# A change to a kernel

A Trainium2 kernel in raw Bass. Each change is traced through the code before it is run; then its result is given, and at the end why.

## The inputs

From the reference program:

~~~python
D_MODEL = 1024
BATCH = 1
SEQ = 256
DEPTH = 2
CHUNK = 64
EPS = 1e-6
GMLP_BLOCK = 128
A_HEADS = 4
A_WIDTH = D_MODEL // 2
A_HEAD_DIM = A_WIDTH // A_HEADS
POOL_WINDOWS = (2, 4, 8, 16)
B_GROUPS = len(POOL_WINDOWS)
B_WIDTH = D_MODEL // 2
B_GROUP_DIM = B_WIDTH // B_GROUPS
AB_IN_WIDTH = 2 * A_WIDTH + B_WIDTH
AB_OUT_WIDTH = A_WIDTH + B_WIDTH
RWKV_HEAD_DIM = 64
RWKV_HEADS = D_MODEL // RWKV_HEAD_DIM
DECAY_RANK = max(32, round(1.8 * D_MODEL ** 0.5 / 32) * 32)
AAA_RANK = max(32, round(1.8 * D_MODEL ** 0.5 / 32) * 32)
MV_RANK = max(32, round(1.3 * D_MODEL ** 0.5 / 32) * 32)
GATE_RANK = max(32, round(0.6 * D_MODEL ** 0.8 / 32) * 32)
GN_EPS = 64e-5
FFN_HIDDEN = ((8 * D_MODEL // 3 + 255) // 256) * 256
N_EVEN = (DEPTH + 1) // 2
N_ODD = DEPTH // 2
DEPTH_2 = 1
CONV_DIM = 1024
CONV_KERNEL = 31
N_HEADS = 8
QK_NOPE_DIM = 128
QK_ROPE_DIM = 64
V_HEAD_DIM = 128
Q_LORA_RANK = 384
KV_LORA_RANK = 256
ROPE_THETA = 10000.0
Q_BLOCK = 128
N_BRANCHES = 2
def setup_inputs(seed=0):
    out = dict(first_inputs(seed))
    for name, value in second_inputs(seed + 1).items():
        if name != "x":
            out[name + "_2"] = value
    return out
def setup_inputs(seed=0):
    import zlib
    import numpy as np
    out = dict(_drawn_inputs(seed))
    spreads = {}
    factors = {'ffn_norm': 2.889,
     'final_norm': 2.98,
     'sgu_gain': 6.13,
     'rwkv_w1': 8.0,
     'rwkv_w2': 8.0,
     'rwkv_a0': 3.2,
     'rwkv_a1': 3.386,
     'rwkv_a2': 3.439,
     'rwkv_k_k': 3.658,
     'rwkv_ln_w': 3.125,
     'rwkv_ln_b': 6.662,
     'b_ada_2': 3.875,
     'g_pre_mix_2': 7.677,
     'g_post_mix_2': 28.172,
     'g_pre_mlp_2': 24.687,
     'g_post_mlp_2': 30.048,
     'conv_b_2': 64.0,
     'conv_norm_g_2': 44.976,
     'conv_norm_b_2': 200.0,
     'q_norm_g_2': 8.0,
     'kv_norm_g_2': 8.0}
    for name, (base, spread) in spreads.items():
        noise = np.random.default_rng([zlib.crc32(name.encode()), seed]).standard_normal(out[name].shape)
        drawn = base * np.exp(spread * noise) if base else spread * noise
        out[name] = __import__('jax').numpy.asarray(drawn.astype(out[name].dtype))
    for name, factor in factors.items():
        out[name] = (out[name] * factor).astype(out[name].dtype)
    return out
~~~

## The kernel

This version passes the check below. Parts that the changes do not touch are left out, as marked.

~~~python
from contextlib import ExitStack
import numpy as np
import concourse.bass as bass
from concourse import mybir
F32 = mybir.dt.float32
F32R = mybir.dt.float32r
I32 = mybir.dt.int32
ACT = mybir.ActivationFunctionType
ALU = mybir.AluOpType
AX_X = mybir.AxisListType.X
P = 128
D = 1024
SEQ = 256
NT = SEQ // P
# ... lines 15 to 31 left out
QL, KL = 384, 256
# ... lines 33 to 46 left out
MEPS = P
# ... lines 48 to 86 left out
SHARED = {
    "ff_act": (("ffn0.act", 22), ("ffn1.act", 22), ("mlp.act", 16)),
    "ff_mT": (("ffn0.mT", 11), ("ffn1.mT", 11), ("mlp.mT", 16)),
    "ff_h": (("ffn0.h", 11), ("ffn1.h", 11), ("mlp.h", 16)),
    "ff_gh": (("ffn0.gh", 11), ("ffn1.gh", 11), ("mlp.gh", 16)),
    "ff_gl": (("ffn0.gl", 11), ("ffn1.gl", 11), ("mlp.gl", 16)),
# ... lines 93 to 103 left out
    "pe_8": (("ffn0.T", 4), ("lq.T", 3)),
    "pe_9": (("mix1.T", 4), ("ro_T", 3)),
# ... lines 106 to 108 left out
    "pe_18": (("ffn0.out", 3), ("ffn1.out", 3), ("ukv.k", 1), ("out.t", 4), ("mlp.out", 3)),
# ... lines 110 to 114 left out
    "act_1": (("mix0.sq", 1), ("wkv.t4c", 4), ("gn_sq", 4), ("pre2.std", 2)),
    "act_2": (("mix0.std", 1), ("wkv.t8a", 4), ("gn_std", 4), ("pre2.xh", 4)),
    "act_3": (("mix0.xh", 8), ("wkv.r2a", 4), ("rw.xh", 4), ("post2.sq", 4)),
    "act_4": (("u_ready", 2), ("ffn1.sq", 1), ("post2.std", 2)),
    "act_5": (("v_ready", 2), ("wkv.r4a", 4), ("ffn1.std", 1)),
    "act_6": (("v_std", 1), ("ffn1.xh", 8)),
    "act_7": (("zb_ready", 2), ("wkv.done", 4), ("fin.sq", 2)),
# ... lines 122 to 128 stand in the diff
    "act_15": (("mix1.std", 2), ("u_put", 4)),
    "act_16": (("mix1.hA", 8), ("lat_std", 1)),
    "act_17": (("rk", 2), ("rank", 3), ("gatev", 8)),
    "act_18": (("sig", 4), ("lq.xh", 5)),
# ... lines 133 to 141 stand in the diff
    "act_28": (("wkv.x2c", 4), ("conv_pe", 1)),
    "act_29": (("wkv.gkvc", 4), ("csq", 2)),
    "act_30": (("wkv.x4c", 4), ("cv_std", 1)),
    "act_31": (("wkv.t2c", 4), ("cv_act", 8), ("post2.a", 2)),
    "act_32": (("wkv.r1c", 4), ("cv.xh", 2), ("pre2.hA", 8)),
    "act_33": (("wkv.mtc", 4), ("ym.xh", 4), ("post1.a", 2)),
    "act_34": (("wkv.hc", 4), ("post1.sq", 4)),
    "act_35": (("acc_zero", 3), ("post1.std", 2)),
    "act_36": (("gate_out", 4), ("pre2.sq", 2)),
    "dve_1": (("mix0.ss", 1), ("wkv.y8", 4), ("y_gated", 4), ("post2.add", 4)),
    "dve_2": (("mix0.rs", 1), ("wkv.y1", 4), ("rw.xl", 8)),
    "dve_3": (("cols", 1), ("mix1.add", 4)),
    "dve_4": (("wst", 1), ("ffn1.ss", 1)),
    "dve_5": (("mix0.xl", 8), ("ffn1.rs", 1)),
# ... lines 156 to 162 stand in the diff
    "dve_13": (("ffn0.rs", 1), ("pre.hT", 8)),
    "dve_14": (("ffn0.xl", 8), ("pre.xl", 8)),
# ... lines 165 to 173 stand in the diff
    "dve_24": (("scaled", 16),),
    "dve_25": (("wkv.bk", 4), ("at.p", 16)),
    "dve_26": (("wkv.gb", 4), ("at.xl", 8)),
    "dve_27": (("wkv.gk", 4), ("cv_c", 2)),
    "dve_28": (("wkv.x", 4), ("cv_ss", 1)),
    "dve_29": (("wkv.t1", 4), ("cv_n", 2)),
    "dve_30": (("wkv.y2", 4), ("yb", 4)),
# ... lines 181 to 197 left out
def B(name):
    return BASE.get(name, 0)
# ... lines 200 to 261 left out
def build(nc, A, masks_d, pool_d, out):
    plan = make_plan()
    ctx = ExitStack()
    with ctx:
# ... lines 266 to 268 left out
        def S(name):
            name = HOME.get(name, name)
            if name not in sems:
                sems[name] = ctx.enter_context(nc.semaphore(name.replace(".", "_")))
            return sems[name]
# ... lines 274 to 280 left out
        xh = sb("xh", [P, KT, SEQ], F32R)
# ... lines 282 to 284 left out
        wide = sb("wide", [P, 11 * 2048])
# ... lines 286 to 300 left out
        def W(i, off=0, n=2048):
            return wide[:, i * 2048 + off:i * 2048 + off + n]
# ... lines 303 to 305 left out
        eps = masks[:, MEPS:MEPS + 1]
# ... lines 307 to 321 left out
        NORMS = ("mix0", "ffn0", "mix1", "ffn1", "fin", "pre", "post1", "pre2", "post2")
        nss = {n: sm(2) for n in NORMS}
        nsd = {n: sm(2) for n in NORMS}
        nrs = {n: sm(2) for n in NORMS}
        vss, vsd, vrs = sm(2), sm(2), sm(2)
        qss, qsd, qrs = sm(4), sm(4), sm(4)
# ... lines 328 to 339 left out
        u_fin = W3(4, NT)
# ... lines 341 to 386 left out
        def _(sp):
            def load_block(name):
# ... lines 389 to 397 left out
                for src, dst in sources(name):
                    sp.dma_start(dst, src).then_inc(raw_loaded[s], 16)
# ... lines 400 to 451 left out
            def load_ffn(l):
                uses, _ = plan.at[f"ffn{l}"]
                gate, up, down = A["ffn_w_gate"][l], A["ffn_w_up"][l], A["ffn_w_down"][l]
                def load_gu(c):
                    n0 = c * FC if isinstance(c, int) else sp.snap(c * FC)
                    for k in range(2):
                        dst = raw[:, k, :].rearrange("p (a n) -> p a n", a=4)
# ... lines 459 to 580 left out
        def _(pe):
# ... lines 582 to 819 left out
            pooled = W3(2, 4, 0, 1024)
# ... lines 821 to 855 left out
            tile_transposes("mix1", 0)
            spin(7, 8)
            tile_transposes("mix1", 1)
# ... lines 859 to 1214 left out
                tile_transposes("pre", 0)
# ... lines 1216 to 1219 left out
                tile_transposes("pre", 1)
# ... lines 1221 to 1251 left out
            lat = W(3, 0, 2 * 704).rearrange("p (t n) -> p t n", t=NT)
# ... lines 1253 to 1376 left out
            sq = W3(5, KT)
# ... lines 1378 to 1432 left out
        def _(act):
            n_chain = [0]
            def link(ins):
                ins.then_inc(S("act_chain"), 1)
                n_chain[0] += 1
                act.wait_ge(S("act_chain"), B("act_chain") + n_chain[0])
# ... lines 1439 to 1465 left out
            def norm_hi(name, gain, base, dst=None, sem=".xh", kps=range(4)):
                for kp in kps:
                    act.wait_ge(S(name + ".T"), B(name + ".T") + kp + 1)
                    for j in range(2):
                        kt = 2 * kp + j
                        d = xh if dst is None else dst
                        act.activation(d[:, kt, :], ps[:, 4 + kp, j * SEQ:(j + 1) * SEQ], ACT.Identity,
                                       scale=col(gain, base + kt)).then_inc(S(name + sem), 1)
            def modulated(name, t, k, scale, shift, n):
                act.wait_ge(S(name + ".T"), B(name + ".T") + 2 * t + k + 1)
                for j in range(4):
                    kt = 4 * k + j
                    act.activation(hT_of[name][:, kt, t * P:(t + 1) * P], turned(name, t, k)[:, j, :], ACT.Identity,
                                   scale=scale[:, kt:kt + 1], bias=shift[:, kt:kt + 1]).then_inc(S(name + ".hA"), 1)
# ... lines 1480 to 1583 left out
            act.activation(wh[:, s0, D:2 * D], raw[:, s0, D:2 * D], ACT.Copy).then_inc(hi_ready[s0], 1)
# ... lines 1585 to 1589 left out
            act.wait_ge(S("mix0.rs"), B("mix0.rs") + 1)
# ... lines 1591 to 1593 left out
            for t in range(NT):
                act.activation(za[:, t, AW:D], ps[:, t, :], ACT.Gelu, scale=nrs["mix0"][:, t:t + 1]).then_inc(S("v_ready"), 1)
            split(("ab_in", 0, 0))
            act.wait_ge(S("v_ss"), B("v_ss") + 1)
            act.activation(vsd, vss, ACT.Sqrt).then_inc(S("v_std"), 1)
            split(("ab_in", 0, 1))
            used(act, ("ab_in", 2, 1))
            for t in range(NT):
                act.activation(zb[:, t, :], ps[:, 2 + t, :], ACT.Copy, scale=nrs["mix0"][:, t:t + 1]).then_inc(S("zb_ready"), 1)
            split(("ab_out", 1, 1), ("ab_out", 0, 1))
            used(act, ("ab_in", 0, 0))
            for b in range(2):
                act.wait_ge(S("yb_T"), B("yb_T") + b + 1)
                for j in range(2):
                    kt = 2 * b + j
                    act.activation(xh[:, kt, :], ps[:, 6 + b, j * SEQ:(j + 1) * SEQ], ACT.Identity,
                                   scale=col("pool_scale", kt)).then_inc(S("ab.yh"), 1)
            used(act, ("ab_in", 0, 1))
            for t in range(NT):
                act.activation(za[:, t, 0:AW], ps[:, t, :], ACT.Gelu, scale=nrs["mix0"][:, t:t + 1]).then_inc(S("u_ready"), 1)
# ... lines 1614 to 1625 left out
            act.wait_ge(S("ffn0.rs"), B("ffn0.rs") + 1)
# ... lines 1627 to 1640 left out
            for t in range(NT):
                act.wait_ge(S("ffn0.add"), B("ffn0.add") + 2 * (t + 1))
                row_square("mix1", h[:, t, :], t, W3(2, NT)[:, t, :])
                act.wait_ge(S("mix1.sq"), B("mix1.sq") + t + 1)
                act.activation(nsd["mix1"][:, t:t + 1], nss["mix1"][:, t:t + 1], ACT.Sqrt, bias=eps).then_inc(S("mix1.std"), 1)
            for t, k in ((0, 1), (1, 0)):
                act.wait_ge(S("mix1.T"), B("mix1.T") + 2 * t + k + 1)
                for j in range(4):
                    kt = 4 * k + j
                    act.activation(hT_of["mix1"][:, kt, t * P:(t + 1) * P], turned("mix1", t, k)[:, j, :], ACT.Identity,
                                   scale=col("mix_norm", KT + kt)).then_inc(S("mix1.hA"), 1)
# ... lines 1652 to 1657 left out
            def mix_hi(n, what, k):
                act.wait_ge(S("mixed"), B("mixed") + n + 1)
                if n:
                    used(act, ("krv"[n - 1], 1, k))
                act.activation(xh[:, 4 * k:4 * k + 4, :], mixes[what][:, 4 * k:4 * k + 4, :], ACT.Copy).then_inc(S("rkv.xh"), 1)
            def take(n, what, c):
                used(act, (what, c, 1))
                for t in range(NT):
                    act.activation(rkv[what][:, t, c * 512:(c + 1) * 512], ps[:, 2 * c + t, :], ACT.Copy).then_inc(S("rkv"), 1)
            def logistic(n, dst, name):
                for t in range(NT):
                    for c in range(2):
                        act.wait_ge(S("logit"), B("logit") + 4 * n + 2 * t + c + 1)
                        act.activation(dst[:, t, c * 512:(c + 1) * 512], ps[:, 4 + 2 * t + c, :], ACT.Sigmoid).then_inc(S(name), 1)
            mix_hi(0, "k", 0)
            mix_hi(0, "k", 1)
            for t in range(NT):
                act.wait_ge(S("rank_T"), B("rank_T") + t + 1)
                act.activation(rk[:, t, 0:P], ps[:, 2 * t, 0:P], ACT.Copy)
                act.activation(rk[:, t, P:288], ps[:, 2 * t + 1, 0:GRANK], ACT.Copy).then_inc(S("rk"), 1)
            act.wait_ge(S("rk_T"), B("rk_T") + 1)
            act.activation(lowr[0:RANK, 0:SEQ], ps[0:RANK, 4, 0:SEQ], ACT.Tanh).then_inc(S("rank"), 1)
            act.activation(lowr[0:RANK, SEQ:2 * SEQ], ps[0:RANK, 4, SEQ:2 * SEQ], ACT.Copy).then_inc(S("rank"), 1)
# ... lines 1681 to 1692 left out
            act.wait_ge(S("kk"), B("kk") + 1)
            act.wait_ge(S("mixed"), B("mixed") + 3)
            act.activation(W3(0, NT), W3(10, NT), ACT.Square).then_inc(S("kk_sq"), 1)
            split(("r", 1, 1))
            act.wait_ge(S("kk_ss"), B("kk_ss") + 1)
            act.activation(kss, kss, ACT.Sqrt).then_inc(S("kk_norm"), 1)
# ... lines 1699 to 1707 left out
            def decay_exps(n):
# ... lines 1709 to 1714 left out
                act.activation(W(buf, 512, 512), ps[:, 4 + n, :], ACT.Exp, scale=DECAY).then_inc(S("cum_read"), 1)
            decay_exps(0)
            decay_exps(1)
            for n in range(2 * NT):
                buf = DECAY_BUF[n % 2]
                act.wait_ge(S("cum_prev"), B("cum_prev") + n + 1)
                act.activation(W(buf, 1536, 512), W(buf, 1024, 512), ACT.Exp, scale=-DECAY).then_inc(S("exps"), 1)
# ... lines 1722 to 1727 left out
            act.activation(pc[:, 0:32], ps[:, 4, P - 2:P + 30], ACT.Exp, scale=-DECAY).then_inc(S("pc"), 1)
# ... lines 1729 to 1735 left out
            def out_of_two(sem, b, dst, done, n=512, at=0, before=None):
                def step(g):
# ... lines 1738 to 1740 left out
                    act.activation(tmps[g % 2][dst].rearrange("p (b n) -> p b n", b=2), ps[:, 4 * (g % 2) + b:4 * (g % 2) + b + 2, at:at + n],
                                   ACT.Copy).then_inc(S("wkv." + done), 1)
                return step
            def out_of_pair(sem, dst, done, before=None):
                def step(g):
# ... lines 1746 to 1748 left out
                    act.activation(tmps[g % 2][dst].rearrange("p (x b n) -> p b x n", x=2, b=2),
                                   banks(g, 0).rearrange("p b (x n) -> p b x n", x=2), ACT.Copy).then_inc(S("wkv." + done), 1)
                return step
            def out_of_one(sem, b, dst, done, n):
                def step(g):
                    act.wait_ge(S("wkv." + sem), B("wkv." + sem) + g + 1)
                    act.activation(tmps[g % 2][dst][:, 0:n], bank(g, b)[:, 0:n], ACT.Copy).then_inc(S("wkv." + done), 1)
                return step
            def gkv_out(g):
                act.wait_ge(S("wkv.gkv"), B("wkv.gkv") + g + 1)
                act.activation(tmps[g % 2]["ga"].rearrange("p (b j x c) -> p b j x c", b=2, j=4, x=2)[:, :, :, 0, :],
                               banks(g, 2, 256).rearrange("p b (j c) -> p b j c", j=4), ACT.Copy).then_inc(S("wkv.gkvc"), 1)
            def h_out(g):
                act.wait_ge(S("wkv.q"), B("wkv.q") + g + 1)
                act.wait_ge(S("wkv.eh"), B("wkv.eh") + g + 1)
                act.activation(W3(0, NT)[:, g % 2, HALF(g)].rearrange("p (b i c) -> p b i c", b=2, i=4),
                               banks(g, 0).rearrange("p b (i c) -> p b i c", i=4)[:, :, :, 0:64], ACT.Copy).then_inc(S("wkv.hc"), 1)
            def e_out(g):
                act.wait_ge(S("wkv.qT"), B("wkv.qT") + g + 1)
                act.activation(E2(wide, g % 2, 4 * (g // 2), 4), bank(g, 0), ACT.Copy).then_inc(S("wkv.done"), 1)
            y = W3(0, NT)
            def gate_out(hh, t):
                act.wait_ge(S("gate_T"), B("gate_T") + 2 * hh + t + 1)
                act.activation(GATE(xl_plain, hh, t), ps[:, 2 + 4 * t, :], ACT.Copy).then_inc(S("gate_out"), 1)
            def group_square(hh, t):
                o = slice(512 * hh, 512 * hh + 512)
                act.wait_ge(S("centred"), B("centred") + 2 * hh + t + 1)
                act.activation(W3(10, NT)[:, t, o], y[:, t, o], ACT.Square).then_inc(S("gn_sq"), 1)
            def group_std(hh, t):
                o = slice(t * RH + 8 * hh, t * RH + 8 * hh + 8)
                act.wait_ge(S("gn_var"), B("gn_var") + 2 * hh + t + 1)
                act.activation(gvar[:, o], gvar[:, o], ACT.Sqrt).then_inc(S("gn_std"), 1)
# ... lines 1781 to 1832 left out
            def zeros(i):
                act.activation(W3(i, 16), ident.unsqueeze(1).to_broadcast([P, 16, P]), ACT.Copy, scale=0.0).then_inc(S("acc_zero"), 1)
# ... lines 1835 to 1843 left out
            act.wait_ge(S("ffn1.rs"), B("ffn1.rs") + 1)
# ... lines 1845 to 1849 left out
            def second_glu_block():
# ... lines 1851 to 1854 left out
                act.activation(wh[:, s, 0:1024], raw[:, s, 0:1024], ACT.Copy).then_inc(S("glu.half"), 1)
                act.activation(wh[:, s, 1024:SLOT], raw[:, s, 1024:SLOT], ACT.Copy).then_inc(hi_ready[s], 1)
            ffn_loop("ffn1", u_, l_, (32, 32, 16), ACT.Silu, lambda: split(("glu", 0, 0)), second_glu_block, late_vectors)
            for t in range(NT):
                act.wait_ge(S("ffn1.add"), B("ffn1.add") + 2 * (t + 1))
                row_square("fin", h[:, t, :], t, W3(3, NT)[:, t, :])
                act.wait_ge(S("fin.sq"), B("fin.sq") + t + 1)
                act.activation(nsd["fin"][:, t:t + 1], nss["fin"][:, t:t + 1], ACT.Identity, bias=eps).then_inc(S("fin.std"), 1)
                act.wait_ge(S("fin.u"), B("fin.u") + 2 * (t + 1))
                row_square("pre", u_fin[:, t, :], t, W3(9, NT)[:, t, :])
                act.wait_ge(S("fin.std"), B("fin.std") + t + 1)
                act.wait_ge(S("pre.sq"), B("pre.sq") + t + 1)
                act.activation(nsd["pre"][:, t:t + 1], nsd["fin"][:, t:t + 1], ACT.Sqrt, scale=EPS, bias=nss["pre"][:, t:t + 1])\
                   .then_inc(S("pre.std"), 1)
# ... lines 1869 to 1875 left out
            act.activation(nss["fin"], nsd["fin"], ACT.Sqrt).then_inc(S("fin.root"), 1)
            split(("glu", 1, 0))
            act.activation(unused, eps, ACT.Sigmoid)
# ... lines 1879 to 1884 left out
            nxt = [("glu", 2, 0), ("glu", 2, 1), ("glu", 3, 0), ("glu", 3, 1), ("lat", 0, 0), ("lat", 0, 1), ("lat", 1, 0)]
            up_ = U_PAD(wide)
            def u_put(c):
                act.wait_ge(S("u_T"), B("u_T") + c + 1)
                act.activation(up_[:, 2 * c:2 * c + 2, CK - 1:CK - 1 + SEQ], ps[:, 4 + c, :].rearrange("p (a n) -> p a n", a=2),
                               ACT.Copy).then_inc(S("u_put"), 1)
            for c in range(4):
# ... lines 1892 to 1900 left out
                    u_put(c)
                if c == 0:
                    act.activation(unused, eps, ACT.Sigmoid)
            split(("lat", 1, 1))
            lat = W(3, 0, 2 * 704).rearrange("p (t n) -> p t n", t=NT)
            used(act, ("lat", 0, 1))
            for t in range(NT):
# ... lines 1908 to 1919 stand in the diff
                used(act, ("gate", c, 1))
                if c == 0:
                    act.wait_ge(S("gates"), B("gates") + 4)
                for t in range(NT):
# ... lines 1924 to 1929 stand in the diff
                        act.activation(latent(0, kt), ps[:, 4 + kt // 2, (kt % 2) * SEQ:(kt % 2 + 1) * SEQ], ACT.Identity,
                                       scale=col("q_norm_g_2", kt) if kt < 3 else col("kv_norm_g_2", kt - 3)).then_inc(S("lq.xh"), 1)
            split(("uq", 1), ("uq", 2))
            qn = W3(4, NH)
            kn = W3(9, NH)
            nxt = [[("uq", 3)], [("ukv", 0)], [("ukv", 1)], []]
            for j in range(4):
                used(act, ("uq", j))
                act.activation(qn[:, 2 * j:2 * j + 2, :], ps[:, j % 2, :].rearrange("p (a n) -> p a n", a=2), ACT.Copy).then_inc(S("qn"), 1)
                split(*nxt[j])
            qraw = W(8, 0, 2 * 9 * 64).rearrange("p (t n) -> p t n", t=NT)
            for t in range(NT):
                act.activation(qraw[:, t, 0:512], ps[:, 2 + t, :], ACT.Copy).then_inc(S("qraw"), 1)
            qr = W(1, 256, 5 * SEQ).rearrange("p (a n) -> p a n", a=5)
            diags = DIAGS(W)
            def diag_taps(i):
# ... lines 1946 to 1948 left out
                for d, (kt, k) in zip(diags[i % 2], batch):
                    c = CONVW + kt * CK + k
                    act.activation(d, ident, ACT.Copy, scale=cols[:, c:c + 1]).then_inc(S("diag"), 1)
            act.activation(unused, eps, ACT.Exp)
            split(("attn_out", 0, 0))
            for j in range(2):
# ... lines 1955 to 1958 left out
                for b in range(2):
                    act.activation(kn[:, 4 * j + 2 * b:4 * j + 2 * b + 2, :], ps[:, UKV_BANK[j] + b, :].rearrange("p (a n) -> p a n", a=2), ACT.Copy)\
                       .then_inc(S("kn"), 1)
                if j:
                    for b in range(3):
                        n = 2 if b < 2 else 1
                        act.wait_ge(S("ro_T"), B("ro_T") + b + 1)
                        act.activation(qr[:, 2 * b:2 * b + n, :], ps[:, 4 + b, 0:n * SEQ].rearrange("p (a n) -> p a n", a=n), ACT.Copy)\
                           .then_inc(S("ro_put"), 1)
# ... lines 1968 to 1972 left out
                for t in range(NT):
                    act.activation(vt[:, t, j * 512:(j + 1) * 512], ps[:, UKV_BANK[j] + 2 + t, :], ACT.Copy).then_inc(S("vt"), 1)
            pp = [W3(10, NT, 512 * b, 512) for b in range(2)]
            pT = [W(8, 1152 + b * 384, 384) for b in range(2)]
            def weights_T(i):
# ... lines 1978 to 1980 left out
                act.activation(pT[i % 2], ps[:, 2 + i % 2, 0:384], ACT.Copy).then_inc(S("at.pT"), 1)
            def out_hi(i):
                act.wait_ge(S("at.o"), B("at.o") + i + 1)
                act.activation(xh[:, i, :], ps[:, 4 + i % 2, 0:SEQ], ACT.Copy).then_inc(S("at.xh"), 1)
            def exps(i):
                b = i % 2
                act.wait_ge(S("at.sc"), B("at.sc") + 2 * (i + 1))
                for t in range(NT):
                    nk = P * (t + 1)
                    act.activation(pp[b][:, t, 0:nk], pp[b][:, t, 0:nk], ACT.Exp, scale=-1.0, bias=amax[:, 2 * b + t:2 * b + t + 1],
                                   accum_out=asum[:, 2 * b + t:2 * b + t + 1]).then_inc(S("at.e"), 1)
# ... lines 1992 to 2010 left out
            for kt in range(KT - CONV_PE, KT):
                act.activation(W3(2, KT)[:, kt, :], CONV_OUT(ps, kt), ACT.Identity, bias=col("conv_b_2", kt)).then_inc(S("conv_pe"), 1)
            split(("attn_out", 1, 1))
            cv = W3(2, KT)
            for k in range(2):
# ... lines 2016 to 2019 left out
                act.activation(W3(5, KT)[:, o, :], cv[:, o, :], ACT.Square).then_inc(S("csq"), 1)
            split(("conv_out", 0, 0))
            act.wait_ge(S("cv_ss"), B("cv_ss") + 1)
            act.activation(lowr[:, 256:512], lowr[:, 256:512], ACT.Sqrt).then_inc(S("cv_std"), 1)
            act.activation(unused, eps, ACT.Silu)
            split(("conv_out", 0, 1))
            for k in range(2):
# ... lines 2027 to 2033 left out
                act.activation(xh[:, o, :], cv[:, o, :], ACT.Copy).then_inc(S("cv.xh"), 1)
# ... lines 2035 to 2046 left out
            def post_square(t, c):
                act.wait_ge(S("out.t"), B("out.t") + 2 * t + c + 1)
                half_square("post1", t, c, nss["post1"][:, t:t + 1] if c else left[:, t:t + 1])
                act.wait_ge(S("post1.sq"), B("post1.sq") + 2 * t + c + 1)
                if c == 0:
                    act.activation(left_eps[:, t:t + 1], left[:, t:t + 1], ACT.Identity, bias=eps).then_inc(S("post1.a"), 1)
                else:
                    act.wait_ge(S("post1.a"), B("post1.a") + t + 1)
                    act.activation(nsd["post1"][:, t:t + 1], nss["post1"][:, t:t + 1], ACT.Sqrt, bias=left_eps[:, t:t + 1])\
                       .then_inc(S("post1.std"), 1)
            def row_std(t):
                act.wait_ge(S("post1.add"), B("post1.add") + 2 * (t + 1))
                row_square("pre2", h[:, t, :], t, W3(9, NT)[:, t, :])
                act.wait_ge(S("pre2.sq"), B("pre2.sq") + t + 1)
                act.activation(nsd["pre2"][:, t:t + 1], nss["pre2"][:, t:t + 1], ACT.Sqrt, bias=eps).then_inc(S("pre2.std"), 1)
# ... lines 2062 to 2076 left out
            for t in range(NT):
                for c in range(2):
# ... lines 2079 to 2083 left out
                    act.wait_ge(S("post2.sq"), B("post2.sq") + 2 * t + c + 1)
                    if c == 0:
                        act.activation(left_eps[:, 2 + t:3 + t], left[:, 2 + t:3 + t], ACT.Identity, bias=eps).then_inc(S("post2.a"), 1)
                act.wait_ge(S("post2.a"), B("post2.a") + t + 1)
                act.activation(nsd["post2"][:, t:t + 1], nss["post2"][:, t:t + 1], ACT.Sqrt, bias=left_eps[:, 2 + t:3 + t])\
                   .then_inc(S("post2.std"), 1)
        @block.vector
        def _(v):
            n_chain = [0]
            def link(ins):
                ins.then_inc(S("dve_chain"), 1)
                n_chain[0] += 1
                v.wait_ge(S("dve_chain"), B("dve_chain") + n_chain[0])
# ... lines 2097 to 2109 left out
            def mean_square(src, n, dst, junk):
                return v.tensor_tensor_reduce(out=junk, in0=src, in1=src, scale=1.0 / n, scalar=EPS, op0=ALU.mult, op1=ALU.add,
                                              accum_out=dst)
            def row_scales(name):
                v.tensor_tensor_reduce(out=hn[:, 0, :], in0=h[:, 0, :], in1=h[:, 0, :], scale=1.0 / D, scalar=0.0, op0=ALU.mult,
                                       op1=ALU.add, accum_out=nss[name][:, 0:1]).then_inc(S(name + ".ss"), 1)
                v.wait_ge(S(name + ".std"), B(name + ".std") + 1)
                v.reciprocal(nrs[name], nsd[name]).then_inc(S(name + ".rs"), 1)
            def norm_factors(name):
                v.tensor_tensor_reduce(out=hn[:, 0, :], in0=h[:, 0, :], in1=h[:, 0, :], scale=1.0 / D, scalar=0.0, op0=ALU.mult,
                                       op1=ALU.add, accum_out=nss[name][:, 0:1]).then_inc(S(name + ".ss"), 1)
                v.wait_ge(S(name + ".std"), B(name + ".std") + 1)
                link(v.reciprocal(nrs[name], nsd[name]))
            def norm(name):
                norm_factors(name)
                for t in range(NT):
                    v.tensor_scalar(hn[:, t, :], h[:, t, :], nrs[name][:, t:t + 1], None, ALU.mult).then_inc(S(name + ".hn"), 1)
# ... lines 2127 to 2133 left out
            def normed(name, t):
                v.wait_ge(S(name + ".std"), B(name + ".std") + t + 1)
                link(v.reciprocal(nrs[name][:, t:t + 1], nsd[name][:, t:t + 1]))
                for k in range(2):
                    src = (u_fin if name == "pre" else h)[:, t, k * 512:(k + 1) * 512]
                    v.tensor_scalar(hn[:, t, k * 512:(k + 1) * 512], src, nrs[name][:, t:t + 1], None, ALU.mult).then_inc(S(name + ".hn"), 1)
# ... lines 2140 to 2291 left out
                v.tensor_copy(W(2, b * 512, 512), ps[:, 6 + b, :]).then_inc(S("pooled"), 1)
# ... lines 2293 to 2326 left out
            def gained_turn(t, k):
                v.wait_ge(S("mix1.T"), B("mix1.T") + 2 * t + k + 1)
                for j in range(4):
                    kt = 4 * k + j
                    v.tensor_scalar(hT[:, kt, t * P:(t + 1) * P], turned("mix1", t, k)[:, j, :], col("mix_norm", KT + kt), None, ALU.mult)\
                     .then_inc(S("mix1.hT"), 1)
            def difference(t):
                v.wait_ge(S("mix1.hT"), B("mix1.hT") + 4 * (t + 1))
                v.wait_ge(S("mix1.hA"), B("mix1.hA") + 4 * (t + 1))
# ... lines 2336 to 2338 left out
                v.tensor_tensor(xx[:, :, a:b], hT[:, :, a - 1:b - 1], hT[:, :, a:b], ALU.subtract).then_inc(S("mix1.xx"), 1)
            for t, c in ((0, 0), (0, 1), (1, 0)):
                add_down("ffn0", u_, t, c)
            v.wait_ge(S("ffn0.add"), B("ffn0.add") + 2)
# ... lines 2343 to 2345 left out
            v.wait_ge(S("ffn0.add"), B("ffn0.add") + 4)
# ... lines 2347 to 2350 left out
            v.wait_ge(S("mix1.xx"), B("mix1.xx") + 2)
            def mix(i, dst):
# ... lines 2353 to 2355 left out
                m.then_inc(S("mixed"), 1)
# ... lines 2357 to 2372 left out
            r, k, vv, sig, rate, kk = W3(4, NT), W3(5, NT), W3(6, NT), W3(7, NT), W3(8, NT), W3(10, NT)
# ... lines 2374 to 2382 left out
            v.wait_ge(S("mixed"), B("mixed") + 3)
            v.tensor_tensor(kk, k, vec(9, 0), ALU.mult).then_inc(S("kk"), 1)
            split(("r", 1, 0))
            v.wait_ge(S("kk_sq"), B("kk_sq") + 1)
# ... lines 2387 to 2412 left out
            for t in range(NT):
                for c in range(2):
# ... lines 2415 to 2417 left out
                    v.wait_ge(S("cum_read"), B("cum_read") + n + 1)
# ... lines 2419 to 2426 left out
                    v.tensor_tensor(kk[:, t, o], kk[:, t, o], W(buf, 1536, 512), ALU.mult).then_inc(S("scaled"), 1)
# ... lines 2428 to 2465 left out
            def one_more(sem, b, dst, done):
# ... lines 2467 to 2472 left out
            def one_more_than(src, ready, dst, done, free=None):
                def step(g):
# ... lines 2475 to 2477 left out
                    v.tensor_tensor(eight(tmps[g % 2][dst]), eight(tmps[g % 2][src]), mask8("unit"), ALU.add).then_inc(S("wkv." + done), 1)
                return step
            def out_of_one(sem, b, dst, done, n):
                def step(g):
                    v.wait_ge(S("wkv." + sem), B("wkv." + sem) + g + 1)
                    v.tensor_copy(tmps[g % 2][dst][:, n:2 * n], bank(g, b)[:, 0:n]).then_inc(S("wkv." + done), 1)
# ... lines 2484 to 2489 left out
            def state_out(g):
# ... lines 2491 to 2496 left out
                v.tensor_tensor(WKV_F(W, t + 1)[:, o].rearrange("p (i c) -> p i c", i=4), bank(g, 3 - t)[:, 256:512].rearrange("p (i c) -> p i c", i=4),
                                unit.unsqueeze(1).to_broadcast([P, 4, CH]), ALU.add).then_inc(S("wkv.st"), 1)
# ... lines 2499 to 2609 left out
            add_linear("o", "mix1.add", 0)
            split_lo(0, plan.at["ffn1"][0][0])
            norm_lo("ffn1", "ffn_norm", KT, kps=(0, 1))
            add_linear("o", "mix1.add", 1)
            split_lo(1, plan.at["ffn1"][0][1])
            norm_lo("ffn1", "ffn_norm", KT, kps=(2, 3))
            v.wait_ge(S("mix1.add"), B("mix1.add") + 4)
            row_scales("ffn1")
            v.wait_ge(S("ffn1.rs"), B("ffn1.rs") + 1)
# ... lines 2619 to 2627 left out
            for t in range(NT):
                for c in range(2):
# ... lines 2630 to 2632 left out
                    v.tensor_tensor(u_fin[:, t, o], h[:, t, o], W(8, c * 512, 512), ALU.mult).then_inc(S("fin.u"), 1)
            v.wait_ge(S("fin.u"), B("fin.u") + 4)
# ... lines 2635 to 2638 left out
            v.tensor_copy(xh[:, 0:4, 0:P], hT_of["pre"][:, 0:4, 0:P]).then_inc(S("pre.xD"), 1)
# ... lines 2640 to 2645 left out
            v.wait_ge(hi_ready[s_], use_ + 1)
            v.tensor_tensor(wl[:, s_, 1024:SLOT], raw[:, s_, 1024:SLOT], f32(wh[:, s_, 1024:SLOT]), ALU.subtract).then_inc(lo_ready[s_], 1)
            modulation(1, 3, sc2, "g_pre_mlp_2")
            modulated("pre", 1, 1, sc1, modc)
            for k in range(2):
                v.wait_ge(S("pre.xh"), B("pre.xh") + 2 + k)
                modulated_lo("pre", 1, k)
# ... lines 2653 to 2661 stand in the diff
            taps = [(kt, k) for tiles in CONV_DVE for k in range(CK) for kt in tiles]
            step_of = {tap: n + 1 for n, tap in enumerate(taps)}
            def conv(n):
                for _ in range(min(n, len(taps))):
                    kt, k = taps.pop(0)
                    w = cols[:, CONVW + kt * CK + k:CONVW + kt * CK + k + 1]
                    src = upad[:, kt, k:k + SEQ]
                    if k == 0:
                        v.wait_ge(S("u_put"), B("u_put") + kt // 2 + 1)
                        m = v.tensor_scalar(cv[:, kt, :], src, w, col("conv_b_2", kt), ALU.mult, ALU.add)
                    else:
                        v.wait_ge(S("conv_step"), B("conv_step") + step_of[kt, k - 1])
                        m = v.scalar_tensor_tensor(out=cv[:, kt, :], in0=src, scalar=w, in1=cv[:, kt, :], op0=ALU.mult, op1=ALU.add)
                    m.then_inc(S("conv_step"), 1)
            def gain_rows():
                v.wait_ge(S("gates_T"), B("gates_T") + 1)
                v.wait_ge(S("post_vec"), B("post_vec") + 32)
                for n, dst in enumerate((gb1, gb2)):
                    for b in range(2):
                        o = slice(b * 512, (b + 1) * 512)
                        v.tensor_tensor(dst[:, o], ps[:, 4 + 2 * n + b, :], W(6, n * D + b * 512, 512), ALU.mult).then_inc(S("gates"), 1)
            split(("glu", 1, 1))
            def angles():
                v.wait_ge(S("pos"), B("pos") + 16)
                link(v.tensor_copy(posf, posi[:, :]))
# ... lines 2687 to 2691 left out
                link(m)
                link(v.tensor_scalar(turns, ang, float(1 / (2 * np.pi)), 12582912.0, ALU.mult, ALU.add))
                link(v.tensor_scalar(turns, turns, 12582912.0, None, ALU.subtract))
                for part in (6.28125, 0.0019340515136718750, float(2 * np.pi - 6.28125 - 0.0019340515136718750)):
                    link(v.scalar_tensor_tensor(out=ang, in0=turns, scalar=-part, in1=ang, op0=ALU.mult, op1=ALU.add))
                link(v.tensor_scalar(lowr[:, 0:64], ang, -3.1415925, 3.1415925, ALU.max, ALU.min))
                link(v.scalar_tensor_tensor(out=ang, in0=lowr[:, 0:64], scalar=-1.0, in1=lowr[:, 0:64], op0=ALU.mult, op1=ALU.max))
                v.tensor_scalar(lowr[:, 64:128], ang, -1.0, float(np.pi / 2), ALU.mult, ALU.add).then_inc(S("angle"), 1)
            nxt = [("glu", 2, 0), ("glu", 2, 1), ("glu", 3, 0), ("glu", 3, 1), ("lat", 0, 0), ("lat", 0, 1), ("lat", 1, 0)]
            for c in range(4):
# ... lines 2702 to 2705 left out
                if c:
                    conv(3)
                else:
                    angles()
                for n, name in enumerate(nxt[max(2 * c - 1, 0):2 * c + 1]):
# ... lines 2711 to 2713 left out
                    if c:
                        conv(5 if c == 3 else 6 + n)
                if c == 0:
                    conv(10)
            split(("lat", 1, 1))
            conv(5)
            split(("gate", 0, 0))
# ... lines 2721 to 2738 stand in the diff
                conv(7)
            split(("gate", 3, 1), ("uq", 0))
            for b in range(3):
                v.wait_ge(S("lq.xh"), B("lq.xh") + min(2 * b + 2, 5))
                for kt in range(2 * b, min(2 * b + 2, 5)):
                    v.scalar_tensor_tensor(out=latent(1, kt), in0=ps[:, 4 + b, (kt % 2) * SEQ:(kt % 2 + 1) * SEQ],
                                           scalar=col("q_norm_g_2", kt) if kt < 3 else col("kv_norm_g_2", kt - 3), in1=f32(latent(0, kt)),
                                           op0=ALU.mult, op1=ALU.subtract).then_inc(S("lq.xl"), 1)
            conv(14)
            for name, n in [(("uq", 1), 7), (("uq", 2), 7), (("uq", 3), 9), (("ukv", 0), 9), (("ukv", 1), 0)]:
                split(name)
                conv(n)
            qraw = W(8, 0, 2 * 9 * 64).rearrange("p (t n) -> p t n", t=NT)
            ro = W(3, 0, 1280).rearrange("p (t n) -> p t n", t=NT)
            v.wait_ge(S("qraw"), B("qraw") + 2)
            v.wait_ge(S("lq.T"), B("lq.T") + 3)
            for t in range(NT):
                m = v.tensor_copy(qraw[:, t, 512:576], lat[:, t, QL + KL:704])
            link(m)
            v.wait_ge(S("sincos"), B("sincos") + 1)
            ropet = W(10, 0, 2 * 288)
            for t in range(NT):
                src = qraw[:, t, :].rearrange("p (h x c) -> p h x c", x=2, c=32)
                dst = ro[:, t, 0:576].rearrange("p (h x c) -> p h x c", x=2, c=32)
                sn = lowr[:, t * 32:(t + 1) * 32].unsqueeze(1).to_broadcast([P, 9, 32])
                cs = lowr[:, 64 + t * 32:64 + (t + 1) * 32].unsqueeze(1).to_broadcast([P, 9, 32])
                ta = ropet[:, 0:288].rearrange("p (h c) -> p h c", c=32)
                tb = ropet[:, 288:576].rearrange("p (h c) -> p h c", c=32)
                v.tensor_tensor(dst[:, :, 0, :], src[:, :, 0, :], cs, ALU.mult)
                v.tensor_tensor(dst[:, :, 1, :], src[:, :, 1, :], cs, ALU.mult)
                v.tensor_tensor(ta, src[:, :, 1, :], sn, ALU.mult)
                link(v.tensor_tensor(tb, src[:, :, 0, :], sn, ALU.mult))
                v.tensor_tensor(dst[:, :, 0, :], dst[:, :, 0, :], ta, ALU.subtract)
# ... lines 2772 to 2778 stand in the diff
                b = i % 2
                v.wait_ge(S("at.e"), B("at.e") + 2 * (i + 1))
                link(v.reciprocal(arec[:, 2 * b:2 * b + 2], asum[:, 2 * b:2 * b + 2]))
                for t in range(NT):
                    nk = P * (t + 1)
                    v.tensor_scalar(pp[b][:, t, 0:nk], pp[b][:, t, 0:nk], arec[:, 2 * b + t:2 * b + t + 1], None, ALU.mult)\
# ... lines 2785 to 2788 left out
            def scored(i):
# ... lines 2790 to 2793 left out
                for t in range(NT):
                    nk = P * (t + 1)
                    v.tensor_tensor_reduce(out=pp[b][:, t, 0:nk], in0=ps[:, b, t * SEQ:t * SEQ + nk], in1=causal[t], scale=-SCALE, scalar=3e38,
                                           op0=ALU.add, op1=ALU.min, accum_out=amax[:, 2 * b + t:2 * b + t + 1]).then_inc(S("at.sc"), 1)
            for i in range(0, NH, 2):
                scored(i)
                conv(3)
                finish(i)
                conv(1)
# ... lines 2803 to 2805 left out
                conv(2)
                finish(i + 1)
                conv(1)
# ... lines 2809 to 2812 left out
                conv(5)
            out_lo(NH - 2)
            conv(2)
            out_lo(NH - 1)
            conv(len(taps))
            sq = W3(5, KT)
            def tile_sum(first):
                for n in (4, 2, 1):
                    src = cv if n == 4 and first else sq
# ... lines 2822 to 2881 left out
            def added(name, t, n):
                v.wait_ge(S(name + ".std"), B(name + ".std") + t + 1)
# ... lines 2884 to 2892 left out
            v.wait_ge(S("fin.h"), B("fin.h") + 2)
            def gained_part(t, c):
                v.wait_ge(S("out.t"), B("out.t") + 2 * t + c + 1)
                v.wait_ge(S("post1.sq"), B("post1.sq") + 2 * t + c + 1)
# ... lines 2897 to 2921 left out
            for t in range(NT):
                for c in range(2):
# ... lines 2924 to 2927 left out
                    v.wait_ge(S("post2.sq"), B("post2.sq") + 2 * t + c + 1)
# ... lines 2929 to 2977 left out
def E2(wide, t, i, n=1):
# ... lines 2979 to 3032 left out
~~~

## The check

Each version is built for the chip and then run in the instruction-level simulator with its race detector on. The run must end, and the outputs must be finite and agree with the reference within bounds. A version can fail by a data race, a semaphore race, a deadlock, NaN or inf, wrong values, a read of memory that it has not written, or a refusal by the build. The simulator fills memory that was never written with NaN and refuses most reads of bytes that still belong to an earlier tile. The race detector takes semaphore waits and drains, with what follows from them, as order. Queue order serves between TensorE's matmuls and transposes, except in the row-tile case below; on another engine it does not order a compute instruction's write after an earlier compute instruction's read, whatever the distance. It also counts as data races, when nothing orders them, two engines on one PSUM bank and 32-partition quadrant, reads included; two matmuls from different row tiles of one tiling mode into one bank and quadrant; and two Pool instructions in which different Q7 cores both read or both write the same 16 partitions, the cores being counted from each operand's start partition. A wait on an engine's compute instruction covers its earlier compute instructions. Most reads of SBUF or PSUM bytes last written under another tensor's name are refused, padding included.

## Change 1, to the kernel above

~~~diff
--- before.py
+++ after.py
@@ -122,7 +122,7 @@
     "act_8": (("ab.yh", 4), ("fin.std", 2)),
     "act_9": (("ab.xh", 2), ("pre.sq", 2), ("fin.root", 1)),
     "act_10": (("in0.hi", 1), ("ffn0.sq", 1), ("pre.std", 2)),
-    "act_11": (("ffn0.std", 1), ("pre.xh", 3)),
+    "act_11": (("ffn0.std", 1), ("pre.xh", 3), ("fin.h", 2)),
     "act_12": (("ffn0.xh", 8), ("pre.hA", 8), ("sincos", 1)),
     "act_13": (("c_act", 1), ("rw_mu", 1), ("glu.half", 1), ("glu_s", 8)),
     "act_14": (("mix1.sq", 2), ("lat", 4)),
@@ -133,9 +133,9 @@
     "act_19": (("rate", 4), ("qn", 4)),
     "act_20": (("rkv.xh", 6), ("vt", 4)),
     "act_21": (("rkv", 12), ("at.pT", 8)),
-    "act_22": (("kk_sq", 1), ("qraw", 2)),
+    "act_22": (("kk_sq", 1), ("lat_n", 4), ("qraw", 2)),
     "act_23": (("kk_norm", 1), ("kn", 4)),
-    "act_24": (("cum_read", 4), ("ro_put", 3)),
+    "act_24": (("cum_read", 4), ("lat_ss", 4), ("ro_put", 3)),
     "act_25": (("exps", 4), ("diag", 31)),
     "act_26": (("pc", 1), ("at.e", 16)),
     "act_27": (("wkv.ar", 4), ("at.xh", 8)),
@@ -156,7 +156,7 @@
     "dve_6": (("v_ss", 1), ("ffn1.xl", 8)),
     "dve_7": (("v_normed", 2), ("ffn1.add", 4)),
     "dve_8": (("ya", 8), ("pre.xD", 1)),
-    "dve_9": (("pooled", 2), ("wkv.st", 4), ("fin.h", 2)),
+    "dve_9": (("pooled", 2), ("wkv.st", 4)),
     "dve_10": (("ab.xl", 8), ("fin.u", 4)),
     "dve_11": (("mix0.add", 4), ("pre.hn", 4)),
     "dve_12": (("in0.lo", 1), ("ffn0.ss", 1), ("mix1.xx", 2), ("modc", 2)),
@@ -165,9 +165,9 @@
     "dve_15": (("ffn0.add", 4), ("angle", 1)),
     "dve_16": (("mix1.hT", 8), ("glu", 8)),
     "dve_17": (("mix1.hn", 4), ("gates", 4)),
-    "dve_18": (("mixed", 3), ("lat_ss", 1)),
+    "dve_18": (("mixed", 3), ("fin.rs", 1), ("lat_rs", 1)),
     "dve_19": (("rkv.xl", 24), ("lq.xl", 5)),
-    "dve_20": (("kk", 1), ("lat_n", 4)),
+    "dve_20": (("kk", 1),),
     "dve_21": (("kk_ss", 1), ("conv_step", 217)),
     "dve_22": (("bonus", 1), ("roped", 2)),
     "dve_23": (("cum_prev", 4), ("at.sc", 16)),
@@ -1908,12 +1908,25 @@
                 act.activation(lat[:, t, 0:QL], ps[:, t, 0:QL], ACT.Copy).then_inc(S("lat"), 1)
             u_put(3)
             split(("gate", 0, 0), ("gate", 0, 1))
+            def latent_square(t, o, n, dst):
+                act.activation(W(5, t * D + o, n), lat[:, t, o:o + n], ACT.Square, scale=n ** -0.5, accum_out=qss[:, dst:dst + 1])\
+                   .then_inc(S("lat_ss"), 1)
+            act.wait_ge(S("lat"), B("lat") + 2)
+            for t in range(NT):
+                latent_square(t, 0, QL, t)
             used(act, ("lat", 1, 1))
             for t in range(NT):
                 act.activation(lat[:, t, QL:704], ps[:, 2 + t, 0:KL + ROPE], ACT.Copy).then_inc(S("lat"), 1)
+            act.wait_ge(S("lat"), B("lat") + 4)
+            for t in range(NT):
+                latent_square(t, QL, KL, 2 + t)
+            act.wait_ge(S("lat_ss"), B("lat_ss") + 4)
+            act.activation(qsd, qss, ACT.Sqrt, bias=eps).then_inc(S("lat_std"), 1)
             split(("gate", 1, 0))
-            act.wait_ge(S("lat_ss"), B("lat_ss") + 1)
-            act.activation(qsd, qss, ACT.Sqrt).then_inc(S("lat_std"), 1)
+            act.wait_ge(S("lat_rs"), B("lat_rs") + 1)
+            for t in range(NT):
+                act.activation(lat[:, t, 0:QL], lat[:, t, 0:QL], ACT.Copy, scale=qrs[:, t:t + 1]).then_inc(S("lat_n"), 1)
+                act.activation(lat[:, t, QL:QL + KL], lat[:, t, QL:QL + KL], ACT.Copy, scale=qrs[:, 2 + t:3 + t]).then_inc(S("lat_n"), 1)
             gates = wide[:, 6 * 2048:8 * 2048].rearrange("p (t n) -> p t n", t=NT)
             nxt = [[("gate", 1, 1), ("gate", 2, 0)], [("gate", 2, 1), ("gate", 3, 0)], [("gate", 3, 1), ("uq", 0)], [("uq", 1), ("uq", 2)]]
             for c in range(4):
@@ -1924,6 +1937,10 @@
                     act.activation(gates[:, t, c * 512:(c + 1) * 512], ps[:, 2 * (c % 2) + t, :], ACT.Sigmoid).then_inc(S("gatev"), 1)
                 if c < 3:
                     split(*nxt[c])
+                if c == 1:
+                    act.wait_ge(S("fin.rs"), B("fin.rs") + 1)
+                    for t in range(NT):
+                        act.activation(h[:, t, :], u_fin[:, t, :], ACT.Copy, scale=nrs["fin"][:, t:t + 1]).then_inc(S("fin.h"), 1)
                 if c == 2:
                     for kt in range(5):
                         act.wait_ge(S("lq.T"), B("lq.T") + kt // 2 + 1)
@@ -2653,9 +2670,7 @@
             split(("glu", 1, 0))
             v.memset(upad[:, :, 0:CK - 1], 0.0)
             v.wait_ge(S("fin.root"), B("fin.root") + 1)
-            link(v.reciprocal(nrs["fin"], nss["fin"]))
-            for t in range(NT):
-                v.tensor_scalar(h[:, t, :], u_fin[:, t, :], nrs["fin"][:, t:t + 1], None, ALU.mult).then_inc(S("fin.h"), 1)
+            v.reciprocal(nrs["fin"], nss["fin"]).then_inc(S("fin.rs"), 1)
             ub = lowr[:, 512:1024].rearrange("p (t n) -> p t n", t=NT)
             gb1, gb2 = GB1(W), side
             cv = W3(2, KT)
@@ -2721,18 +2736,11 @@
             conv(5)
             split(("gate", 0, 1))
             lat = W(3, 0, 2 * 704).rearrange("p (t n) -> p t n", t=NT)
-            v.wait_ge(S("lat"), B("lat") + 4)
-            for t in range(NT):
-                mean_square(lat[:, t, 0:QL], QL, qss[:, t:t + 1], W(5, t * D, QL))
-                m = mean_square(lat[:, t, QL:QL + KL], KL, qss[:, 2 + t:3 + t], W(5, t * D + 512, KL))
-            m.then_inc(S("lat_ss"), 1)
-            conv(4)
+            conv(5)
+            v.wait_ge(S("lat_std"), B("lat_std") + 1)
+            v.reciprocal(qrs, qsd).then_inc(S("lat_rs"), 1)
             split(("gate", 1, 0))
-            v.wait_ge(S("lat_std"), B("lat_std") + 1)
-            link(v.reciprocal(qrs, qsd))
-            for t in range(NT):
-                v.tensor_scalar(lat[:, t, 0:QL], lat[:, t, 0:QL], qrs[:, t:t + 1], None, ALU.mult).then_inc(S("lat_n"), 1)
-                v.tensor_scalar(lat[:, t, QL:QL + KL], lat[:, t, QL:QL + KL], qrs[:, 2 + t:3 + t], None, ALU.mult).then_inc(S("lat_n"), 1)
+            conv(8)
             conv(8)
             for name in [("gate", 1, 1), ("gate", 2, 0), ("gate", 2, 1), ("gate", 3, 0)]:
                 split(name)
@@ -2772,7 +2780,7 @@
                 link(v.tensor_tensor(dst[:, :, 1, :], dst[:, :, 1, :], tb, ALU.add))
                 v.tensor_copy(ro[:, t, 576:640], ro[:, t, 512:576]).then_inc(S("roped"), 1)
             split(("attn_out", 0, 0))
-            conv(16)
+            conv(7)
             pp = [W3(10, NT, 512 * b, 512) for b in range(2)]
             causal = [masks[:, MI["causal"] - P * t:MI["causal"] + P] for t in range(NT)]
             def finish(i):
~~~

### Trace

1. The diff in order.
- SHARED rows: `fin.h` moves from dve_9 to act_11. `lat_n` (4) moves from dve_20 to act_22. `lat_ss` moves from dve_18 (1) to act_24 (4). dve_18 gains `fin.rs` and `lat_rs`.
- ACT before the gates: four `latent_square` calls write W(5) and `qss`. The Sqrt gains `bias=eps`. Four in-place scalings of `lat` read `qrs`.
- ACT gate loop at c == 1: two Copies take `u_fin` to `h`, scaled by `nrs["fin"]`.
- DVE: the `fin` reciprocal now increments `fin.rs`, and the `h` products are gone. The latent means and scalings are gone, and `qrs` increments `lat_rs`.
- Conv counts: 4 to 5, one added conv(8), and 16 to 7.

2. Semaphore order inside the shared homes.
- act_11: ffn0.std 1, pre.xh 3, fin.h 2, so the fin.h base is 4 and DVE waits for 6. pre.xh belongs to the `pre` phase and fin.h to the gate loop, both on ACT in that order.
- act_22: kk_sq 1, then lat_n to 5, then qraw to 7. ACT issues kk_sq, the scalings, then `qraw`.
- act_24: cum_read to 4, lat_ss to 8, ro_put to 11, issued in that order.
- dve_18: mixed to 3, fin.rs to 4, lat_rs to 5. DVE does `mixed` in the RWKV part, then the fin reciprocal, then the latent one.
- Each of these homes keeps one incrementing engine, and the Trainium skill (PSUM page) calls the ScalarE and VectorE queues strict FIFO. No wait can be met by a foreign increment.

3. Do the increment counts match? `latent_square` runs for dst 0, 1, then 2, 3: four, against `B("lat_ss") + 4`. The scalings give two per t, four `lat_n`. The `h` copies give two. `fin.rs` and `lat_rs` give one each. The counts agree.

The two `link` calls that vanish lower `n_chain`, and each wait follows the Python counter, so it stays consistent. Whether `dve_chain` precedes another name in a shared row is in left-out lines.

4. Are `lat` reads on ACT after its own writes ordered? The first two squares read lat[:, t, 0:384] after `act.wait_ge(S("lat"), B("lat") + 2)`, and the last two read 384:640 after `+ 4`. The copies into 384:704 do not touch 0:384, which the first squares may still be reading. The in-place scalings write 0:640 after the squares read it. ACT's queue does not order that, but `act.wait_ge(S("lat_ss"), B("lat_ss") + 4)` stands in between and covers all four.

5. The arithmetic. Before: sum(x*x)/n plus EPS as the seed, then Sqrt. Now: Square with scale n**-0.5 gives x*x/n, accumulated by `accum_out`, then Sqrt with `bias=eps`. The `pre2.std` line uses `bias=eps` in the same role on a mean square. Columns: q in 0 and 1, kv in 2 and 3. The scalings read `qrs[:, t:t+1]` and `qrs[:, 2 + t:3 + t]`, which match. Copy with a [P,1] scale appears in `zb_ready` too, and every operand is SBUF fp32.

6. Junk output W(5, t*D + o, n): t = 0 covers 0..384 and 384..640; t = 1 covers 1024..1408 and 1408..1664. All are inside W(5) and disjoint. The old junk was 0..384 and 512..768, so 384..512 is newly touched, as is 1408..1536.

Could DVE or PE still be using W(5)? `u_put(3)` comes just before and waits for `u_T`, whose transposes read the last glu products, so earlier DVE work is behind it. After that DVE shows only splits and `conv` on cv, which is W3(2, KT). The later W(5) user printed is `csq`/`sq`, long afterwards. GB1(W) is not printed, but a buffer kept in W(5) would be wiped by `sq`, so its place there is unlikely.

7. `qss`, `qsd`, `qrs`. ACT writes qsd after the lat_ss wait. DVE waits `lat_std` + 1 before the reciprocal, and ACT waits `lat_rs` + 1 before reading qrs. Each hand-off has its wait.

8. Can ACT and DVE block each other here? ACT: split gate 0 0 and 0 1, squares, used lat 1 1, copies, Sqrt, split gate 1 0, wait lat_rs. DVE: split lat 1 1, conv, split gate 0 0, conv, split gate 0 1, conv(5), wait lat_std, reciprocal, split gate 1 0. PE's lat 1 1 needs DVE's lo half of it, which is issued before any of these waits. ACT's Sqrt precedes its gate 1 0 split and needs nothing from DVE's later code. No cycle shows.

9. The DVE wait `lat` + 4 is gone. What does DVE still read of `lat`? `v.tensor_copy(qraw[:, t, 512:576], lat[:, t, QL + KL:704])` stands behind `v.wait_ge(S("qraw"), B("qraw") + 2)`, an ACT instruction later than the lat copies and scalings. The overwrite by `ro` (W(3) 0..1280) is covered for ACT by the same wait and for PE's transposes by `lq.T` + 3. PE's own wait on `lat_n` is left out; it resolves through HOME with an unchanged count of 4.

10. `h` and `u_fin`. ACT reads u_fin and nrs after `fin.rs` + 1. DVE issues that reciprocal after the `fin.u` products and after `normed("pre")`, so u_fin's writes and DVE's reads of old h are behind it. ACT's own read of h in `row_square("fin", ...)` was followed by its wait on `fin.sq`, so the write after read is ordered.
The reader of new h, DVE's post1 part, follows `v.wait_ge(S("fin.h"), B("fin.h") + 2)`.

11. Does u_fin survive until c == 1, and is it safely overwritten? It is W(4). The upad memset already preceded the old u_fin reads, so it lies elsewhere; cv is W(2), lat W(3), junk W(5), gates W(6) and W(7). The next printed writer is `qn = W3(4, NH)` on ACT, a write after an ACT read, which the queue does not order. Is there a wait? Before qn stands `used(act, ("uq", j))`. PE's uq matmuls read the latents produced by `lq.xh`, which ACT issues at c == 2, after the h copies at c == 1. PE's wait on `lq.xl`, which DVE raises behind its own wait on `lq.xh`, covers those copies, and `used` carries it back to ACT. Even j = 0 is ordered. A later home for gb1 in W(4) would be destroyed by qn, so gb1 does not sit there either.

12. Conv budget: 4 to 5 adds one, the extra conv(8) adds eight, 16 to 7 removes nine; the sum is unchanged. Nine taps run earlier. A k == 0 tap waits for at most `u_put` + 4, and ACT issues u_put(3) before anything that depends on DVE here. Other taps wait for `conv_step` of their predecessor, already issued in tap order. `conv(len(taps))` still drains the rest.

13. Weighing. No printed line yields a race, a stuck wait or a wrong number. The riskiest new access is ACT's late read of u_fin in W(4) against ACT's own qn write, closed by `used(act, ("uq", j))` through lq.xh. Remaining doubt lies in left-out users of W(4), W(5) and the chain semaphore rows. The forecast is a pass.

Verdict before the run: it passes the check (chance of passing: 84 in 100).

### Result

The version passed the check. It also gave the right result on a Trainium2 chip.

## Why change 1 passed

A near version failed with a data race:

~~~text
RaceCondition: Single-core race (core 0)
READ(wide) without proper synchronization with prior op WRITE(wide) which is Activation instruction #430, but this READ is only synchronized with Activation instructions through #429.
Prior Instruction I-6651 : ACT Activation wait:S[w_used0]>=36 out=[dt.float32@wide_set+6528:[[22528, 128], [1, 320]]] in=[dt.float32@ps_set+1024:[[4096, 128], [1, 320]], 0, 1, 0] func=ActivationFunctionType.Copy  update:S[act_14]++1
[cut]
~~~

From that version to this one:

~~~diff
--- before.py
+++ after.py
@@ -126,5 +126,5 @@
     "act_12": (("ffn0.xh", 8), ("pre.hA", 8), ("sincos", 1)),
     "act_13": (("c_act", 1), ("rw_mu", 1), ("glu.half", 1), ("glu_s", 8)),
-    "act_14": (("mix1.sq", 2), ("lat", 4), ("lat_ss", 4)),
+    "act_14": (("mix1.sq", 2), ("lat", 4)),
     "act_15": (("mix1.std", 2), ("u_put", 4)),
     "act_16": (("mix1.hA", 8), ("lat_std", 1)),
@@ -136,5 +136,5 @@
     "act_22": (("kk_sq", 1), ("lat_n", 4), ("qraw", 2)),
     "act_23": (("kk_norm", 1), ("kn", 4)),
-    "act_24": (("cum_read", 4), ("ro_put", 3)),
+    "act_24": (("cum_read", 4), ("lat_ss", 4), ("ro_put", 3)),
     "act_25": (("exps", 4), ("diag", 31)),
     "act_26": (("pc", 1), ("at.e", 16)),
~~~

The easiest place to break is the home semaphore of `lat_ss`. ACT interleaves the two names: two `lat` copies, two `latent_square` increments, two more `lat` copies, then `act.wait_ge(S("lat"), B("lat") + 4)`. Here act_14 holds only `("mix1.sq", 2), ("lat", 4)`, so that wait asks for 6, which needs all four copies. `lat_ss` lives in act_24, where `cum_read` (4) comes before it and `ro_put` (3) after it, so `lat_ss` + 4 asks for 8.

The near version put `lat_ss` in act_14 too. The wait for 6 was then met by 2 `mix1.sq`, 2 `lat` and the first 2 `lat_ss`, before either second copy had completed. The message fits. Instruction #430 writes wide+6528 = 3 × 2048 + 384, 320 elements, from ps+1024 (bank 2). That is `lat[:, 0, QL:704]`, and the read was ordered only through #429, likely the second square. The reader is not named; it is likely `latent_square(0, QL, KL, 2)`.

The deciding rule comes from the code and the message: when names share one counting semaphore and each wait is counted from its name's base, a name's increments must finish before the next name's begin, or a wait for them can be met too early. Queue order on ACT did not serve for the read.

The trace in hindsight. The forecast was right. Step 2 decided it: it found `lat_ss` in act_24 between `cum_read` and `ro_put`, with running counts of 4, 8 and 11. It did not recount act_14 or name the interleaving of `lat` and `lat_ss`, the real hazard; step 4 relied on that `lat` count. Steps 6 and 11 guessed where gb1 lies, step 3 left the `dve_chain` row open, and step 9 left PE's `lat_n` wait open. The pass settles these for this check, and the chip run gave the right result.

To carry over. When names share one counting semaphore, list the increments in issue order and confirm that each name's run is finished before the next begins, above all where a change inserts new increments between two batches of an existing name.
